# A change to a kernel

A Trainium2 kernel in Tile for eight cores. Each change is traced through the code before it is run; then its result is given, and at the end why.

## The inputs

From the reference program:

~~~python
D_MODEL = 1024
BATCH = 1
SEQ = 512
DEPTH = 1
N_MEM = 256
EPS = 1e-6
D_RNN = D_MODEL
LRU_BLOCKS = 8
LRU_BLOCK = D_RNN // LRU_BLOCKS
LRU_C = 8.0
CONV_W = 4
FOX_HEADS = 8
FOX_HEAD_DIM = D_MODEL // FOX_HEADS
D_FOX = FOX_HEADS * FOX_HEAD_DIM
Q_BLOCK = 128
MEM_HEADS = 4
MEM_HEAD_DIM = D_MODEL // MEM_HEADS
D_MEMATT = MEM_HEADS * MEM_HEAD_DIM
N_BRANCH = 3
D_FF = 4 * D_MODEL
OFF_LRU = 0
OFF_Q = OFF_LRU + D_RNN
OFF_K = OFF_Q + D_FOX
OFF_V = OFF_K + D_FOX
OFF_MQ = OFF_V + D_FOX
OFF_GATE = OFF_MQ + D_MEMATT
OFF_F = OFF_GATE + N_BRANCH * D_MODEL
N_IN = OFF_F + FOX_HEADS
kernel_name = 'hybrid_rglru_fox_memory_block'
_drawn_inputs = setup_float32
def setup_float32(seed: int = 0) -> dict:
    key = jax.random.key(0)
    ks = jax.random.split(key, 26)
    f32 = jnp.float32
    def nrm(k, shape, fan_in):
        return jax.random.normal(k, shape, f32) * (fan_in ** -0.5)
    def gain(k):
        return 1.0 + 0.02 * jax.random.normal(k, (DEPTH, D_MODEL), f32)
    def small(k, shape):
        return 0.01 * jax.random.normal(k, shape, f32)
    a_c = jax.random.uniform(ks[8], (DEPTH, D_RNN), f32, minval=0.9, maxval=0.999)
    a0 = a_c ** (1.0 / LRU_C)
    lru_lambda = jnp.log(a0) - jnp.log1p(-a0)
    return {
        'x': jax.random.normal(ks[0], (BATCH, SEQ, D_MODEL), f32),
        'mem': jax.random.normal(ks[1], (BATCH, N_MEM, D_MODEL), f32),
        'g_mix_pre': gain(ks[2]),
        'w_in': nrm(ks[3], (DEPTH, D_MODEL, N_IN), D_MODEL),
        'conv_w': nrm(ks[4], (DEPTH, CONV_W, D_RNN), CONV_W),
        'conv_b': small(ks[5], (DEPTH, D_RNN)),
        'w_r': nrm(ks[6], (DEPTH, LRU_BLOCKS, LRU_BLOCK, LRU_BLOCK), LRU_BLOCK),
        'b_r': small(ks[7], (DEPTH, LRU_BLOCKS, LRU_BLOCK)),
        'w_i': nrm(ks[9], (DEPTH, LRU_BLOCKS, LRU_BLOCK, LRU_BLOCK), LRU_BLOCK),
        'b_i': small(ks[10], (DEPTH, LRU_BLOCKS, LRU_BLOCK)),
        'lru_lambda': lru_lambda,
        'b_f': jax.random.uniform(ks[11], (DEPTH, FOX_HEADS), f32, minval=1.0, maxval=6.0),
        'g_mem': gain(ks[12]),
        'w_mem_kv': nrm(ks[13], (DEPTH, D_MODEL, 2 * D_MEMATT), D_MODEL),
        'b_gate': small(ks[14], (DEPTH, N_BRANCH, D_MODEL)),
        'w_pa': nrm(ks[15], (DEPTH, D_RNN, D_MODEL), D_RNN),
        'w_pb': nrm(ks[16], (DEPTH, D_FOX, D_MODEL), D_FOX),
        'w_pc': nrm(ks[17], (DEPTH, D_MEMATT, D_MODEL), D_MEMATT),
        'w_o': nrm(ks[18], (DEPTH, D_MODEL, D_MODEL), D_MODEL),
        'g_mix_post': gain(ks[19]),
        'g_mlp_pre': gain(ks[20]),
        'w_up': nrm(ks[21], (DEPTH, D_MODEL, D_FF), D_MODEL),
        'w_down': nrm(ks[22], (DEPTH, D_FF, D_MODEL), D_FF),
        'g_mlp_post': gain(ks[23]),
    }
def setup_float32(seed=0):
    import zlib
    import numpy as np
    out = dict(_drawn_inputs(seed))
    spreads = {}
    factors = {'g_mix_pre': 3.254,
     'b_r': 64.0,
     'b_i': 64.0,
     'g_mem': 8.0,
     'b_gate': 24.585,
     'g_mix_post': 10.343,
     'g_mlp_pre': 43.203,
     'g_mlp_post': 61.891,
     'conv_b': 8.0}
    for name, (base, spread) in spreads.items():
        noise = np.random.default_rng([zlib.crc32(name.encode()), seed]).standard_normal(out[name].shape)
        drawn = base * np.exp(spread * noise) if base else spread * noise
        out[name] = __import__('jax').numpy.asarray(drawn.astype(out[name].dtype))
    for name, factor in factors.items():
        out[name] = (out[name] * factor).astype(out[name].dtype)
    return out
def setup_inputs():
    return {k: jnp.asarray(v).astype(jnp.bfloat16) for k, v in setup_float32(0).items()}
~~~

## The kernel

This version passes the check below. Parts that the changes do not touch are left out, as marked.

~~~python
import math
import concourse.bass as bass
from concourse import mybir
BF = mybir.dt.bfloat16
F32 = mybir.dt.float32
A = mybir.AluOpType
ACT = mybir.ActivationFunctionType
AX = mybir.AxisListType
GROUPS = [list(range(8))]
ALL = ("core_a", "core_b", "hbm")
S = 512
D = 1024
KT = 8
EPS = 1e-6
OFF_Q, OFF_K, OFF_V, OFF_MQ, OFF_G, OFF_F = 1024, 2048, 3072, 4096, 5120, 8192
def input_shard_spec():
    return {
        "conv_w": (None, None, ALL),
        "conv_b": (None, ALL),
        "w_r": (None, ALL, None, None),
        "b_r": (None, ALL, None),
        "w_i": (None, ALL, None, None),
        "b_i": (None, ALL, None),
        "lru_lambda": (None, ALL),
        "b_f": (None, ALL),
        "b_gate": (None, None, ALL),
        "w_pa": (None, None, ALL),
        "w_pb": (None, None, ALL),
        "w_pc": (None, None, ALL),
        "w_up": (None, None, ALL),
        "w_down": (None, ALL, None),
    }
def kernel(tc, ins, outs):
# ... lines 34 to 41 stand in the diff
            mybir.DependencyInfo(mybir.DependencyClass.NoSync, mybir.DependencyReason.DATA),
            reason="order",
        )
    def hold(later, earlier):
        tc.add_manual_dep(
            later.ins, earlier.ins.name,
            mybir.DependencyInfo(mybir.DependencyClass.Sync, mybir.DependencyReason.DATA),
            reason="hold",
        )
    with tc.sbuf_pool(name="const", bufs=1) as cp, tc.sbuf_pool(name="wts", bufs=1) as wp, \
            tc.sbuf_pool(name="act", bufs=1) as ap, tc.sbuf_pool(name="tmp", bufs=2) as tp, \
            tc.psum_pool(name="ps", bufs=8) as pp:
        def psum(shape, dt=F32):
            return pp.tile(shape, dt, tag="b", name="psb")
        w_in = ins["w_in"][0]
        rowa = cp.tile([8, 128], BF, name="rowa")
        nc.scalar.dma_start(out=rowa[:], in_=ins["g_mix_pre"][0].rearrange("(k p) -> k p", p=128))
        xs = []
        for t in range(4):
            x_t = wp.tile([128, D], BF, tag="xin", bufs=6, name=f"x{t}")
            (nc.sync if t % 2 == 0 else nc.scalar).dma_start(out=x_t[:], in_=ins["x"][0][t * 128:(t + 1) * 128, :])
            xs.append(x_t)
        rows = cp.tile([32, 128], BF, name="rows")
        nc.vector.memset(rows[:], 0.0)
        vec_src = [
            (0, ins["g_mem"][0].rearrange("(k p) -> k p", p=128)),
            (8, ins["g_mlp_pre"][0].rearrange("(k p) -> k p", p=128)),
            (16, ins["conv_w"][0]),
            (20, ins["conv_b"][:, :]),
            (21, ins["b_r"][0]),
            (22, ins["b_i"][0]),
            (23, ins["lru_lambda"][:, :]),
            (24, ins["b_gate"][0]),
        ]
        bf_bc = cp.tile([128, 1], BF, name="bf_bc")
        def load_cols(name, off, n, src=None):
            w = wp.tile([128, KT, n], BF, name=name) if n != 128 else wp.tile([128, KT, n], BF, tag="w128", bufs=6, name=name)
            src = w_in if src is None else src
            nc.sync.dma_start(out=w[:], in_=src[:, bass.ds(off, n)].rearrange("(k p) n -> p k n", p=128))
            return w
        w_lru = load_cols("w_lru", sp_pid * 128, 128)
        w_vf = wp.tile([128, KT, 132], BF, name="w_vf")
        nc.sync.dma_start(out=w_vf[:, :, 0:128], in_=w_in[:, bass.ds(sp_pid * 128 + OFF_V, 128)].rearrange("(k p) n -> p k n", p=128))
        nc.sync.dma_start(out=w_vf[:, :, 128:129], in_=w_in[:, bass.ds(sp_pid + OFF_F, 1)].rearrange("(k p) n -> p k n", p=128))
        w_k = load_cols("w_k", sp_pid * 128 + OFF_K, 128)
        w_q = load_cols("w_q", sp_pid * 128 + OFF_Q, 128)
        mems = []
        for t in range(2):
            m_t = wp.tile([128, D], BF, tag="xin", bufs=6, name=f"mem{t}")
            nc.sync.dma_start(out=m_t[:], in_=ins["mem"][0][t * 128:(t + 1) * 128, :])
            mems.append(m_t)
        w_r = wp.tile([128, 128], BF, name="w_r")
        nc.sync.dma_start(out=w_r[:], in_=ins["w_r"][0, 0])
        w_i = wp.tile([128, 128], BF, name="w_i")
        nc.sync.dma_start(out=w_i[:], in_=ins["w_i"][0, 0])
        head = sp_pid // 2
        w_mk = load_cols("w_mk", head * 256, 256, ins["w_mem_kv"][0])
        w_mv = load_cols("w_mv", head * 256 + D, 256, ins["w_mem_kv"][0])
        w_mq = load_cols("w_mq", head * 256 + OFF_MQ, 256)
        w_g = [load_cols(f"w_g{i}", sp_pid * 128 + OFF_G + i * D, 128) for i in range(3)]
        w_pa, w_pb, w_pc = [wp.tile([128, KT, 128], BF, tag="w128", bufs=6, name=nm) for nm in ("w_pa", "w_pb", "w_pc")]
        xres = wp.tile([128, 2, 256], BF, name="xres")
        gpost = wp.tile([128, 256], BF, name="gpost")
        gfin = wp.tile([128, 256], BF, name="gfin")
        w_o = wp.tile([128, D], BF, name="w_o")
        w_up = wp.tile([128, KT, 512], BF, name="w_up")
        w_dn = wp.tile([128, 4, D], BF, name="w_dn")
        def load_p(after):
            l0 = nc.sync.dma_start(out=w_pa[:], in_=ins["w_pa"][0].rearrange("(p k) n -> p k n", k=8))
            hold(l0, after)
            nc.sync.dma_start(out=w_pb[:], in_=ins["w_pb"][0].rearrange("(p k) n -> p k n", k=8))
            nc.sync.dma_start(out=w_pc[:], in_=ins["w_pc"][0].rearrange("(k p) n -> p k n", p=128))
            nc.sync.dma_start(out=w_o[:], in_=ins["w_o"][0][bass.ds(sp_pid * 128, 128), :])
        def load_rowwise():
            for g in range(4):
                cs = slice(g * 256, (g + 1) * 256)
                nc.sync.dma_start(out=xres[32 * g:32 * g + 32, :, :],
                                  in_=ins["x"][0].rearrange("(h q) d -> q h d", h=2)[bass.ds(sp_pid * 32, 32), :, cs])
                nc.sync.dma_start(out=gpost[32 * g:32 * g + 32, :], in_=ins["g_mix_post"][0:1, cs].to_broadcast([32, 256]))
                nc.sync.dma_start(out=gfin[32 * g:32 * g + 32, :], in_=ins["g_mlp_post"][0:1, cs].to_broadcast([32, 256]))
        def load_mlp(after):
            for hh in range(4):
                l0 = nc.sync.dma_start(out=w_up[:, hh * 2:hh * 2 + 2, :],
                                       in_=ins["w_up"][0][hh * 256:(hh + 1) * 256, :].rearrange("(k p) n -> p k n", p=128))
                hold(l0, after)
            for hh in range(4):
                nc.sync.dma_start(out=w_dn[:, hh, :], in_=ins["w_down"][0][hh * 128:(hh + 1) * 128, :])
        nc.scalar.preload_act_table_set("natural_log_exp_and_others")
        ident = cp.tile([128, 128], BF, name="ident")
        nc.gpsimd.memset(ident[:], 0.0)
# ... lines 132 to 138 stand in the diff
        eps_t = cp.tile([128, 1], F32, name="eps_t")
        nc.gpsimd.memset(eps_t[:], EPS)
        lnh_t = cp.tile([128, 1], F32, name="lnh_t")
        nc.gpsimd.memset(lnh_t[:], math.log(0.5))
        posu = cp.tile([128, 512], BF, name="posu")
        nc.gpsimd.memset(posu[:], 1.0)
        nc.gpsimd.affine_select(out=posu[:, 0:128], in_=posu[:, 0:128], compare_op=A.is_ge, fill=0.0, base=0,
                                pattern=[[1, 128]], channel_multiplier=-1)
        maskp = cp.tile([128, 128], BF, name="maskp")
        nc.gpsimd.memset(maskp[:], 0.0)
        nc.gpsimd.affine_select(out=maskp[:], in_=maskp[:], compare_op=A.is_ge, fill=1e30, base=0,
                                pattern=[[-1, 128]], channel_multiplier=1)
        ya_all = ap.tile([128, 8, S], BF, name="ya_all")
        yc_all = ap.tile([128, 8, 2, 256], BF, name="yc_all")
        yb_all = [ap.tile([128, 8, 256], BF, name=f"yb_all{h}") for h in range(2)]
        ox = [ap.tile([128, 2, D], BF, name=f"ox{h}") for h in range(2)]
        u2a = [ap.tile([128, 8, 8, 32], BF, name=f"u2a{h}") for h in range(2)]
# ... lines 156 to 164 stand in the diff
                inc = cc.remote_dma_broadcast_einops(dst, src, remote_sem=sem, repeat=pat, sizes={"k": 8} if "(q k)" in pat else None)
                cc.wait_inc(sem, inc, acquire=[dst])
            pair_state = {}
            def a2a_pair(key, dst, src, t):
                if t == 0:
                    pair_state[key] = (next(sem_it), 0)
                sem, acc = pair_state[key]
                acc += cc.remote_dma_broadcast_einops(dst[:, t, :], src, remote_sem=sem, rearrange="R (S p) f -> S (R p) f")
# ... lines 173 to 178 stand in the diff
            ps_v = psum([128, 8], BF)
# ... lines 180 to 186 stand in the diff
                j2 = tp.tile([128, 512], BF, tag="junk2", name="junk2")
# ... lines 188 to 253 stand in the diff
                    t = tt * 2 + u
# ... lines 255 to 289 stand in the diff
            for t in range(2):
                for k in range(KT):
                    nc.tensor.transpose(ps_m[k // 4][:, k % 4, t, :], mems[t][:, k * 128:(k + 1) * 128], ident[:])
# ... lines 293 to 301 stand in the diff
                nc.tensor.matmul(ps_s[:, 0:n], qT[:, i * 128:(i + 1) * 128], kT[:, 0:n], start=True, stop=False)
                nc.tensor.matmul(ps_s[:, n - 128:n], ident[:], maskp[:], start=False, stop=True)
                lg = tp.tile([128, S], F32, tag="lg", name="lg")
                mn = tp.tile([128, 1], F32, tag="mn", name="mn")
# ... lines 306 to 317 stand in the diff
                    nc.tensor.transpose(pt[:, kb, :], p_tiles[i][:, kb * 128:(kb + 1) * 128], ident[:])
                nc.vector.tensor_copy(pT[:, 0:i + 1, i * 128:(i + 1) * 128], pt[:, 0:i + 1, :])
            def fox_pv(h):
                ps = psum([128, 256])
                for kb in range(2 * h + 2):
                    q0 = max(kb * 128, h * 256)
                    nc.tensor.matmul(ps[:, q0 - h * 256:], v_sb[:, kb, :], pT[:, kb, q0:h * 256 + 256],
# ... lines 325 to 378 stand in the diff
                    nc.tensor.matmul(ps[:], mT[:, k, mt * 128:(mt + 1) * 128], w_mv[:, k, :], start=(k == 0), stop=(k == KT - 1))
                nc.scalar.activation(mv[:, mt, :], ps[:], ACT.Copy, scale=rm[:, mt:mt + 1])
# ... lines 381 to 387 stand in the diff
                nc.scalar.activation(mqh[:, dt, :], ps[:], ACT.Copy, scale=1.0 / 16.0)
                nc.vector.scalar_tensor_tensor(out=mql[:, dt, :], in0=ps[:], scalar=1.0 / 16.0, in1=mqh[:, dt, :],
                                               op0=A.mult, op1=A.subtract)
            tg = ap.tile([128, 3, S], BF, name="tg")
            tanhs = []
            def gate(i, h):
                hs = slice(h * 256, h * 256 + 256)
                ps = proj_T(w_g[i], 0, lambda k: uT[:, k, hs], 256)
                zg = tp.tile([128, 256], F32, tag="zg", name="zg")
                nc.vector.tensor_tensor(out=zg[:], in0=ps[:], in1=rbc[:, hs], op=A.mult)
                tanhs.append(nc.scalar.activation(tg[:, i, hs], zg[:], ACT.Tanh, scale=0.5, bias=hb[:, 2 + i:3 + i]))
            mps = []
            mpT = ap.tile([128, 2, 256], BF, name="mpT")
            gate(0, 0)
            for qt in range(2):
                ps = psum([128, 256])
                qs = slice(qt * 128, (qt + 1) * 128)
                for dt in range(2):
                    nc.tensor.matmul(ps[:], mqh[:, dt, qs], mkT[:, dt, :], start=(dt == 0), stop=False)
                    nc.tensor.matmul(ps[:], mql[:, dt, qs], mkT[:, dt, :], start=False, stop=(dt == 1))
                mn = tp.tile([128, 2], F32, tag="mmn", name="mmn")
                nc.vector.reduce_max(out=mn[:, 0:1], in_=ps[:], axis=AX.X, negate=True)
                nc.vector.tensor_tensor(out=mn[:, 1:2], in0=mn[:, 0:1], in1=rq[:, qt:qt + 1], op=A.mult)
                p = tp.tile([128, 256], BF, tag="mp", name="mp")
                rs = tp.tile([128, 1], F32, tag="rs", name="rs")
                nc.scalar.activation(p[:], ps[:], ACT.Exp, scale=rq[:, qt:qt + 1], bias=mn[:, 1:2], accum_out=rs[:])
                rc = tp.tile([128, 1], F32, tag="rc", name="rc")
                nc.vector.reciprocal(rc[:], rs[:])
                nc.vector.tensor_scalar(out=p[:], in0=p[:], scalar1=rc[:], scalar2=None, op0=A.mult)
                mps.append(p)
            gate(1, 0)
            gate(2, 0)
            for qt in range(2):
                pt = psum([128, 2, 128], BF)
                for mt in range(2):
                    nc.tensor.transpose(pt[:, mt, :], mps[qt][:, mt * 128:(mt + 1) * 128], ident[:])
                nc.vector.tensor_copy(mpT[:, :, qt * 128:(qt + 1) * 128], pt[:])
            def proj_y(w, rhs):
                ps = psum([128, 256])
                for k in range(KT):
                    nc.tensor.matmul(ps[:], w[:, k, :], rhs(k), start=(k == 0), stop=(k == KT - 1))
                return ps
            def part(h, br):
                hs = slice(h * 256, h * 256 + 256)
                if br == 0:
                    return proj_y(w_pa, lambda k: ya_all[:, k, hs])
                if br == 1:
                    return proj_y(w_pb, lambda k: yb_all[h][:, k, :])
                return proj_y(w_pc, lambda k: yc_all[:, (k // 2) * 2 + h, k % 2, :])
            def gated(h, br, ps, name):
                hs = slice(h * 256, h * 256 + 256)
                m = tp.tile([128, 256], F32, tag=name, name=name)
                nc.vector.scalar_tensor_tensor(out=m[:], in0=tg[:, br, hs], scalar=1.0, in1=ps[:], op0=A.add, op1=A.mult)
                return m
            def merge_ab(h, m0):
                m1 = gated(h, 1, part(h, 1), "m1")
                nc.vector.tensor_tensor(out=m0[:], in0=m0[:], in1=m1[:], op=A.add)
            def merge_c(h, m0):
                m2 = gated(h, 2, part(h, 2), "m1")
                mg = tp.tile([128, 256], BF, tag="mg", name="mg")
                v = "c (s t q) -> c s t q"
                nc.vector.tensor_tensor(out=mg[:].rearrange("c (t s q) -> c s t q", t=2, q=16),
                                        in0=m0[:].rearrange(v, t=2, q=16), in1=m2[:].rearrange(v, t=2, q=16), op=A.add)
                return mg
            ycT = ap.tile([128, 2, 256], BF, name="ycT")
            for dt in range(2):
                ps = psum([128, 256])
                for mt in range(2):
                    nc.tensor.matmul(ps[:], mv[:, mt, dt * 128:(dt + 1) * 128], mpT[:, mt, :], start=(mt == 0), stop=(mt == 1))
                yc_cp = nc.scalar.copy(ycT[:, dt, :], ps[:])
            gather(yc_all[:].rearrange("p r d q -> p r (d q)"), ycT[:].rearrange("p d q -> p (d q)"))
            load_mlp(yc_cp)
            gmat = cp.tile([128, 4, 32], F32, name="gmat")
            for g in range(4):
                nc.vector.tensor_reduce(out=gmat[:, g, :], in_=ident[:].rearrange("p (g r) -> p r g", g=4), axis=AX.X, op=A.add)
            emat = cp.tile([128, 2, 32], BF, name="emat")
            esum = cp.tile([128, 16], F32, name="esum")
            nc.vector.memset(emat[:], 0.0)
            nc.vector.tensor_reduce(out=esum[:], in_=ident[:].rearrange("p (r m) -> p m r", m=16), axis=AX.X, op=A.add)
            nc.vector.tensor_copy(emat[:, 0, 0:16], esum[:])
            nc.vector.tensor_copy(emat[:, 1, 16:32], esum[:])
            def rowsum_rstd(src, scale, bias_ap=None):
                j = tp.tile([128, 256], BF, tag="jr", name="jr")
                ss = tp.tile([128, 1], F32, tag="ssr", name="ssr")
                nc.scalar.activation(j[:], src, ACT.Square, accum_out=ss[:])
                ps = psum([128, 1])
                nc.tensor.matmul(ps[:], gmat[:].rearrange("p g r -> p (g r)"), ss[:], start=True, stop=True)
                l = tp.tile([128, 1], F32, tag="rl", name="rl")
                i1 = nc.scalar.activation(l[:], ps[:], ACT.Ln, scale=scale, bias=eps_t[:])
                order(i1, post_ld)
                r = tp.tile([128, 1], F32, tag="rr", name="rr")
                if bias_ap is None:
                    nc.scalar.activation(r[:], l[:], ACT.Exp, scale=-0.5)
                else:
                    nc.scalar.activation(r[:], l[:], ACT.Exp, scale=-0.5, bias=bias_ap)
                return r
            hres = [ap.tile([128, 256], F32, name=f"hres{h}") for h in range(2)]
            def down_x(lhs, w, n, dst, h, t):
                yp = wp.tile([128, D], BF, tag="xin", bufs=6, name="yp")
                for c in range(2):
                    ps = psum([128, 512])
                    for ff in range(n):
                        nc.tensor.matmul(ps[:], lhs(ff), w(ff, c), start=(ff == 0), stop=(ff == n - 1))
                    if c == 0:
                        nc.scalar.copy(yp[:, 0:512], ps[:])
# ... lines 493 to 497 left out
            def fold(src):
                ps = psum([128, 256])
                for t in range(2):
                    for g in range(4):
                        nc.tensor.matmul(ps[32 * g:32 * g + 32, :], emat[:, t, :], src[:, t, g * 256:(g + 1) * 256],
                                         start=(t == 0), stop=(t == 1), tile_position=(0, 32 * g))
                return ps
            def row_sum(src):
                j = tp.tile([128, 256], BF, tag="jr", name="jr")
                ss = tp.tile([128, 1], F32, tag="ssr", name="ssr")
                nc.scalar.activation(j[:], src, ACT.Square, accum_out=ss[:])
                return ss
            def row_rstd(ss, scale, bias_ap=None):
                ps = psum([128, 1])
                nc.tensor.matmul(ps[:], gmat[:].rearrange("p g r -> p (g r)"), ss[:], start=True, stop=True)
                l = tp.tile([128, 1], F32, tag="rl", name="rl")
                i1 = nc.scalar.activation(l[:], ps[:], ACT.Ln, scale=scale, bias=eps_t[:])
                order(i1, post_ld)
                r = tp.tile([128, 1], F32, tag="rr", name="rr")
                if bias_ap is None:
                    nc.scalar.activation(r[:], l[:], ACT.Exp, scale=-0.5)
                else:
                    nc.scalar.activation(r[:], l[:], ACT.Exp, scale=-0.5, bias=bias_ap)
                return r
            def wo_norm(h):
# ... lines 523 to 525 left out
                r = row_rstd(ss, 0.25 / D, lnh_t[:])
                t = tp.tile([128, 256], F32, tag="ot", name="ot")
                nc.vector.scalar_tensor_tensor(out=t[:], in0=ps[:], scalar=r[:], in1=gpost[:], op0=A.mult, op1=A.mult)
                nc.vector.tensor_tensor(out=hres[h][:], in0=t[:], in1=xres[:, h, :], op=A.add)
                ss = row_sum(hres[h][:])
                yield
                r2 = row_rstd(ss, 1.0 / D)
                u2 = tp.tile([128, 256], BF, tag="u2", name="u2")
                nc.vector.tensor_scalar(out=u2[:], in0=hres[h][:], scalar1=r2[:], scalar2=None, op0=A.mult)
                yield
                pt = psum([128, 2, 128], BF)
                for ch in range(2):
                    nc.tensor.transpose(pt[:, ch, :], u2[:, ch * 128:(ch + 1) * 128], ident[:])
                u2t = tp.tile([128, 8, 32], BF, tag="u2t", name="u2t")
                for ch in range(2):
                    nc.vector.tensor_tensor(
                        out=u2t[:, ch::2, :], in0=pt[:, ch, :].rearrange("p (g r) -> p g r", g=4),
                        in1=gmlp[:, ch::2].unsqueeze(2).to_broadcast([128, 4, 32]), op=A.mult)
                gather(u2a[h][:].rearrange("p r k q -> p r (k q)"), u2t[:].rearrange("p k q -> p (k q)"))
                yield
            actT = [wp.tile([128, 4, 2, 128], BF, tag="xin", bufs=6, name=f"actT{h}") for h in range(2)]
            def mlp_up(h, ff):
                ps = psum([128, 256])
                for k in range(KT):
                    nc.tensor.matmul(ps[:], w_up[:, k, ff * 128:(ff + 1) * 128], u2a[h][:, :, k, :],
                                     start=(k == 0), stop=(k == KT - 1))
                rl = tp.tile([128, 256], BF, tag="rlu", name="rlu")
                nc.scalar.activation(rl[:], ps[:], ACT.Relu)
                v4 = rl[:].rearrange("p (s t q) -> p t s q", t=2, q=16)
                nc.vector.tensor_tensor(out=actT[h][:, ff].rearrange("p t (s q) -> p t s q", q=16), in0=v4, in1=v4, op=A.mult)
            def mlp_down(h, t):
                down_x(lambda ff: actT[h][:, ff, t, :], lambda ff, c: w_dn[:, ff, c * 512:(c + 1) * 512], 4, yx, h, t)
            def finish(h):
# ... lines 559 to 561 left out
                r = row_rstd(ss, 1.0 / D)
                t = tp.tile([128, 256], F32, tag="ot", name="ft")
                nc.vector.scalar_tensor_tensor(out=t[:], in0=ps[:], scalar=r[:], in1=gfin[:], op0=A.mult, op1=A.mult)
                fo = tp.tile([128, 256], BF, tag="fo", name="fo")
                nc.vector.tensor_tensor(out=fo[:], in0=t[:], in1=hres[h][:], op=A.add)
                gather(fall[h][:], fo[:])
# ... lines 568 to 581 left out
            post_ld = nc.scalar.preload_act_table_set("natural_log_exp_and_others")
            for th in tanhs:
                order(post_ld, th)
# ... lines 585 to 613 left out
~~~

## The check

Each version is built for the chip and then run in the instruction-level simulator with its race detector on. The run must end, and the outputs must be finite and agree with the reference within bounds. A version can fail by a data race, a semaphore race, a deadlock, NaN or inf, wrong values, a read of memory that it has not written, or a refusal by the build. The simulator fills memory that was never written with NaN and refuses most reads of bytes that still belong to an earlier tile. Tile gives a tile its slot at its first write; tiles of one tag take their slots in the order in which the code first writes them, while other ready work may be reordered; a deadlock over slots is found when the kernel is built. The race detector takes semaphore waits and drains, with what follows from them, as order. Queue order serves between TensorE's matmuls and transposes, except in the row-tile case below; on another engine it does not order a compute instruction's write after an earlier compute instruction's read, whatever the distance. It also counts as data races, when nothing orders them, two engines on one PSUM bank and 32-partition quadrant, reads included; two matmuls from different row tiles of one tiling mode into one bank and quadrant; and two Pool instructions in which different Q7 cores both read or both write the same 16 partitions, the cores being counted from each operand's start partition. A wait on an engine's compute instruction covers its earlier compute instructions. Most reads of SBUF or PSUM bytes last written under another tensor's name are refused, padding included.

## Change 1, to the kernel above

~~~diff
--- before.py
+++ after.py
@@ -34,8 +34,6 @@
     nc = tc.nc
     out = outs[0][0]
     sp_pid = nc.sync.partition_id()
-    pe_pid = nc.tensor.partition_id()
-    dv_pid = nc.vector.partition_id()
     def order(later, earlier):
         tc.add_manual_dep(
             later.ins, earlier.ins.name,
@@ -132,7 +130,6 @@
         nc.gpsimd.affine_select(out=ident[:], in_=ident[:], compare_op=A.not_equal, fill=1.0, base=0,
                                 pattern=[[-1, 128]], channel_multiplier=1)
         identf = cp.tile([128, 128], F32, name="identf")
-        nc.vector.tensor_copy(identf[:], ident[:])
         for n_v, (r0, src) in enumerate(vec_src):
             (nc.scalar if n_v in (2, 3, 4, 5) else nc.gpsimd).dma_start(out=rows[r0:r0 + src.shape[0], :], in_=src)
         nc.gpsimd.dma_start(out=bf_bc[:], in_=ins["b_f"][0:1, 0:1].to_broadcast([128, 1]))
@@ -156,9 +153,11 @@
         yx = [ap.tile([128, 2, D], BF, name=f"yx{i}") for i in range(2)]
         fall = [ap.tile([128, 8, 256], BF, name=f"fall{h}") for h in range(2)]
         shared = [ya_all, yc_all, *yb_all, *ox, *u2a, *yx, *fall]
-        PE = mybir.EngineType.PE
+        ET = mybir.EngineType
         with tc.collective(replica_groups=GROUPS, shared_outs=[b[:] for b in shared], sems=12) as cc, \
-                tc.manual_schedule(engines={PE}):
+                tc.manual_schedule(engines={ET.PE, ET.Activation, ET.DVE, ET.SP}):
+            dv_pid = nc.vector.partition_id()
+            pe_pid = nc.tensor.partition_id()
             sem_it = iter(cc.sems)
             def gather(dst, src, pat="R p f -> S p R f"):
                 sem = next(sem_it)
@@ -173,6 +172,22 @@
                 pair_state[key] = (sem, acc)
                 if t == 1:
                     cc.wait_inc(sem, acc, acquire=[dst[:]])
+            def proj_T(w, n0, rhs, n):
+                ps = psum([128, n])
+                for k in range(KT):
+                    nc.tensor.matmul(ps[:], w[:, k, n0:n0 + 128], rhs(k), start=(k == 0), stop=(k == KT - 1))
+                return ps
+            def rstd_cols(ssum, n, name):
+                r = cp.tile([128, n], F32, name=name)
+                nc.scalar.activation(r[:], ssum, ACT.Ln, scale=1.0 / D, bias=eps_t[:])
+                nc.scalar.activation(r[:], r[:], ACT.Exp, scale=-0.5)
+                return r
+            def bcast_rows(r, n):
+                ps = psum([128, n * 128])
+                for t in range(n):
+                    nc.tensor.matmul(ps[:, t * 128:(t + 1) * 128], r[:, t:t + 1].to_broadcast([128, 128]), identf[:],
+                                     start=True, stop=True)
+                return ps
             uT = ap.tile([128, KT, S], BF, name="uT")
             ssx = cp.tile([128, 2, 4], F32, name="ssx")
             ps_x = [psum([128, 2, 4, 128], BF) for _ in range(4)]
@@ -180,7 +195,8 @@
             nc.tensor.transpose(ps_v[:], rowa[:], ident[0:8, 0:8])
             gpre = cp.tile([128, 8], F32, name="gpre")
             nc.vector.tensor_copy(gpre[:], ps_v[:])
-            for t in range(4):
+            nc.vector.tensor_copy(identf[:], ident[:])
+            for t in (0, 2, 1, 3):
                 for k in range(KT):
                     nc.tensor.transpose(ps_x[k // 2][:, k % 2, t, :], xs[t][:, k * 128:(k + 1) * 128], ident[:])
                 j1 = tp.tile([128, 512], BF, tag="junk1", name="junk1")
@@ -188,66 +204,35 @@
                 nc.scalar.activation(j1[:], xs[t][:, 0:512], ACT.Square, accum_out=ssx[:, 0, t:t + 1])
                 nc.vector.tensor_tensor_reduce(out=j2[:], in0=xs[t][:, 512:], in1=xs[t][:, 512:], scale=1.0, scalar=0.0,
                                                op0=A.mult, op1=A.add, accum_out=ssx[:, 1, t:t + 1])
+            sx = cp.tile([128, 4], F32, name="sx")
+            nc.vector.tensor_tensor(out=sx[:], in0=ssx[:, 0, :], in1=ssx[:, 1, :], op=A.add)
             for k in range(KT):
                 src = ps_x[k // 2][:, k % 2].rearrange("p t q -> p (t q)")
                 if k in (1, 4, 6):
                     nc.scalar.activation(uT[:, k, :], src, ACT.Copy, scale=gpre[:, k:k + 1])
                 else:
                     nc.vector.tensor_scalar(out=uT[:, k, :], in0=src, scalar1=gpre[:, k:k + 1], scalar2=None, op0=A.mult)
-            def rstd_cols(ssum, n, name):
-                r = cp.tile([128, n], F32, name=name)
-                nc.scalar.activation(r[:], ssum, ACT.Ln, scale=1.0 / D, bias=eps_t[:])
-                nc.scalar.activation(r[:], r[:], ACT.Exp, scale=-0.5)
-                return r
-            def bcast_rows(r, n, name):
-                ps = psum([128, n * 128])
-                for t in range(n):
-                    nc.tensor.matmul(ps[:, t * 128:(t + 1) * 128], r[:, t:t + 1].to_broadcast([128, 128]), identf[:],
-                                     start=True, stop=True)
-                bc = ap.tile([128, n * 128], F32, name=name)
-                nc.scalar.copy(bc[:], ps[:])
-                return bc
-            def proj_T(w, n0, rhs, n):
-                ps = psum([128, n])
-                for k in range(KT):
-                    nc.tensor.matmul(ps[:], w[:, k, n0:n0 + 128], rhs(k), start=(k == 0), stop=(k == KT - 1))
-                return ps
+                if k == 4:
+                    rx = rstd_cols(sx[:], 4, "rx")
             full = lambda k: uT[:, k, :]
             ps_l = proj_T(w_lru, 0, full, S)
-            sx = cp.tile([128, 4], F32, name="sx")
-            nc.vector.tensor_tensor(out=sx[:], in0=ssx[:, 0, :], in1=ssx[:, 1, :], op=A.add)
-            rx = rstd_cols(sx[:], 4, "rx")
-            rbc = bcast_rows(rx, 4, "rbc")
+            ps_b = bcast_rows(rx, 4)
+            rbc = ap.tile([128, S], F32, name="rbc")
+            nc.scalar.copy(rbc[:], ps_b[:])
             ps_v = psum([128, 32], BF)
             nc.tensor.transpose(ps_v[:], rows[:], ident[0:32, 0:32])
             vec = cp.tile([128, 32], F32, name="vec")
             nc.vector.tensor_copy(vec[:], ps_v[:])
             gmem, gmlp = vec[:, 0:8], vec[:, 8:16]
             cw, cb, lam = vec[:, 16:20], vec[:, 20:21], vec[:, 23:24]
-            zp = ap.tile([128, 3 + S], F32, name="zp")
-            nc.vector.memset(zp[:, 0:3], 0.0)
-            nc.vector.tensor_tensor(out=zp[:, 3:], in0=ps_l[:], in1=rbc[:], op=A.mult)
-            tr = ap.tile([128, S], F32, name="tr")
-            ti = ap.tile([128, S], F32, name="ti")
-            xc = ap.tile([128, S], BF, name="xc")
-            nc.vector.tensor_scalar(out=tr[:], in0=zp[:, 3:], scalar1=cw[:, 3:4], scalar2=cb, op0=A.mult, op1=A.add)
-            nc.vector.scalar_tensor_tensor(out=ti[:], in0=zp[:, 2:2 + S], scalar=cw[:, 2:3], in1=tr[:], op0=A.mult, op1=A.add)
-            nc.vector.scalar_tensor_tensor(out=tr[:], in0=zp[:, 1:1 + S], scalar=cw[:, 1:2], in1=ti[:], op0=A.mult, op1=A.add)
-            nc.vector.scalar_tensor_tensor(out=xc[:], in0=zp[:, 0:S], scalar=cw[:, 0:1], in1=tr[:], op0=A.mult, op1=A.add)
-            hb = cp.tile([128, 5], F32, name="hb")
-            nc.vector.tensor_scalar(out=hb[:, 0:2], in0=vec[:, 21:23], scalar1=0.5, scalar2=None, op0=A.mult)
-            nc.vector.tensor_scalar(out=hb[:, 2:5], in0=vec[:, 24:27], scalar1=0.5, scalar2=None, op0=A.mult)
             sm = cp.tile([128, 8], F32, name="sm")
             nc.vector.tensor_scalar(out=sm[:, 0:1], in0=lam, scalar1=-1.0, scalar2=None, op0=A.mult)
             nc.vector.tensor_tensor(out=sm[:, 1:2], in0=sm[:, 0:1], in1=lam, op=A.max)
             nc.scalar.activation(sm[:, 2:3], sm[:, 1:2], ACT.Exp, scale=-1.0)
-            sp_ln = nc.scalar.activation(sm[:, 3:4], sm[:, 2:3], ACT.Ln, bias=1.0)
-            nc.vector.tensor_scalar(out=sm[:, 4:5], in0=sm[:, 0:1], scalar1=0.0, scalar2=-4.0, op0=A.max, op1=A.mult)
-            cn = cp.tile([128, 2], F32, name="cn")
-            nc.vector.scalar_tensor_tensor(out=cn[:, 0:1], in0=sm[:, 3:4], scalar=-4.0, in1=sm[:, 4:5], op0=A.mult, op1=A.add)
-            nc.vector.tensor_scalar(out=cn[:, 1:2], in0=cn[:, 0:1], scalar1=2.0, scalar2=None, op0=A.mult)
+            nc.scalar.activation(sm[:, 3:4], sm[:, 2:3], ACT.Ln, bias=1.0)
             v_sb = ap.tile([128, 4, 128], BF, name="v_sb")
             zf = ap.tile([128, 4], F32, name="zf")
+            ps_vf = []
             for tt in range(2):
                 ps = psum([128, 2, 130])
                 for u in range(2):
@@ -255,35 +240,50 @@
                     for k in range(KT):
                         nc.tensor.matmul(ps[:, u, 0:129], uT[:, k, t * 128:(t + 1) * 128], w_vf[:, k, 0:129],
                                          start=(k == 0), stop=(k == KT - 1))
+                ps_vf.append(ps)
+            def zf_evac(tt):
+                nc.vector.tensor_tensor(out=zf[:, tt * 2:tt * 2 + 2].unsqueeze(2), in0=ps_vf[tt][:, :, 128:129],
+                                        in1=rx[:, tt * 2:tt * 2 + 2].unsqueeze(2), op=A.mult)
+            def v_evac(tt):
                 for u in range(2):
                     t = tt * 2 + u
-                    nc.scalar.activation(v_sb[:, t, :], ps[:, u, 0:128], ACT.Copy, scale=rx[:, t:t + 1])
-                    nc.vector.tensor_scalar(out=zf[:, t:t + 1], in0=ps[:, u, 128:129], scalar1=rx[:, t:t + 1], scalar2=None, op0=A.mult)
+                    nc.scalar.activation(v_sb[:, t, :], ps_vf[tt][:, u, 0:128], ACT.Copy, scale=rx[:, t:t + 1])
+            zp = ap.tile([128, 3 + S], F32, name="zp")
+            nc.vector.memset(zp[:, 0:3], 0.0)
+            nc.vector.tensor_tensor(out=zp[:, 3:], in0=ps_l[:], in1=ps_b[:], op=A.mult)
+            tr = ap.tile([128, S], F32, name="tr")
+            ti = ap.tile([128, S], F32, name="ti")
+            xc = ap.tile([128, S], BF, name="xc")
+            nc.vector.tensor_scalar(out=tr[:], in0=zp[:, 3:], scalar1=cw[:, 3:4], scalar2=cb, op0=A.mult, op1=A.add)
+            zf_evac(0)
+            nc.vector.scalar_tensor_tensor(out=ti[:], in0=zp[:, 2:2 + S], scalar=cw[:, 2:3], in1=tr[:], op0=A.mult, op1=A.add)
+            v_evac(0)
+            zf_evac(1)
             lf = ap.tile([128, 6, 4], F32, name="lf")
             nc.vector.tensor_scalar(out=zf[:], in0=zf[:], scalar1=bf_bc[:], scalar2=None, op0=A.add)
-            nc.vector.tensor_scalar(out=lf[:, 0, :], in0=zf[:], scalar1=-1.0, scalar2=None, op0=A.mult)
-            nc.vector.tensor_tensor(out=lf[:, 1, :], in0=zf[:], in1=lf[:, 0, :], op=A.max)
+            nc.vector.scalar_tensor_tensor(out=lf[:, 1, :], in0=zf[:], scalar=-1.0, in1=zf[:], op0=A.mult, op1=A.max)
             nc.scalar.activation(lf[:, 2, :], lf[:, 1, :], ACT.Exp, scale=-1.0)
-            last_ln = nc.scalar.activation(lf[:, 3, :], lf[:, 2, :], ACT.Ln, bias=1.0)
+            nc.scalar.activation(lf[:, 3, :], lf[:, 2, :], ACT.Ln, bias=1.0)
+            v_evac(1)
+            nc.vector.scalar_tensor_tensor(out=tr[:], in0=zp[:, 1:1 + S], scalar=cw[:, 1:2], in1=ti[:], op0=A.mult, op1=A.add)
             nc.vector.scalar_tensor_tensor(out=lf[:, 4, :], in0=zf[:], scalar=0.0, in1=lf[:, 3, :], op0=A.min, op1=A.subtract)
             lhi = ap.tile([128, 4], BF, name="lhi")
+            llo = ap.tile([128, 4], BF, name="llo")
             nc.vector.tensor_copy(lhi[:], lf[:, 4, :])
-            nc.vector.tensor_tensor(out=lf[:, 5, :], in0=lf[:, 4, :], in1=lhi[:], op=A.subtract)
-            llo = ap.tile([128, 4], BF, name="llo")
-            nc.vector.tensor_copy(llo[:], lf[:, 5, :])
+            nc.vector.tensor_tensor(out=llo[:], in0=lf[:, 4, :], in1=lhi[:], op=A.subtract)
             qT = ap.tile([128, S], BF, name="qT")
             kT = ap.tile([128, S], BF, name="kT")
             ps_k = proj_T(w_k, 0, full, S)
             nc.vector.tensor_tensor(out=kT[:], in0=ps_k[:], in1=rbc[:], op=A.mult)
+            nc.vector.scalar_tensor_tensor(out=xc[:], in0=zp[:, 0:S], scalar=cw[:, 0:1], in1=tr[:], op0=A.mult, op1=A.add)
+            hb = cp.tile([128, 5], F32, name="hb")
+            nc.vector.tensor_scalar(out=hb[:, 0:2], in0=vec[:, 21:23], scalar1=0.5, scalar2=None, op0=A.mult)
+            nc.vector.tensor_scalar(out=hb[:, 2:5], in0=vec[:, 24:27], scalar1=0.5, scalar2=None, op0=A.mult)
+            nc.vector.tensor_scalar(out=sm[:, 4:5], in0=sm[:, 0:1], scalar1=0.0, scalar2=-4.0, op0=A.max, op1=A.mult)
+            cn = cp.tile([128, 2], F32, name="cn")
+            nc.vector.scalar_tensor_tensor(out=cn[:, 0:1], in0=sm[:, 3:4], scalar=-4.0, in1=sm[:, 4:5], op0=A.mult, op1=A.add)
+            nc.vector.tensor_scalar(out=cn[:, 1:2], in0=cn[:, 0:1], scalar1=2.0, scalar2=None, op0=A.mult)
             ps_q = proj_T(w_q, 0, full, S)
-            nc.vector.scalar_tensor_tensor(out=qT[:], in0=ps_q[:], scalar=-(128.0 ** -0.5), in1=rbc[:], op0=A.mult, op1=A.mult)
-            ps_c = psum([128, S])
-            for t in range(4):
-                for hl, lv in enumerate((lhi, llo)):
-                    nc.tensor.matmul(ps_c[:, t * 128:], lv[:, t:t + 1].to_broadcast([128, 128]), posu[:, 0:S - t * 128],
-                                     start=(t == 0 and hl == 0), stop=(t == 3 and hl == 1))
-            csum = ap.tile([128, S], F32, name="csum")
-            nc.scalar.copy(csum[:], ps_c[:])
             mT = ap.tile([128, KT, 256], BF, name="mT")
             ssm = cp.tile([128, 2], F32, name="ssm")
             ps_m = [psum([128, 4, 2, 128], BF) for _ in range(2)]
@@ -293,9 +293,31 @@
                 j1 = tp.tile([128, D], BF, tag="junk3", bufs=1, name="junk3")
                 nc.scalar.activation(j1[:], mems[t][:], ACT.Square, accum_out=ssm[:, t:t + 1])
             rm = rstd_cols(ssm[:], 2, "rm")
+            nc.scalar.preload_act_table_set("exp_and_others")
+            nc.vector.scalar_tensor_tensor(out=qT[:], in0=ps_q[:], scalar=-(128.0 ** -0.5), in1=rbc[:], op0=A.mult, op1=A.mult)
+            def mT_evac(ks, act):
+                for k in ks:
+                    src = ps_m[k // 4][:, k % 4].rearrange("p t q -> p (t q)")
+                    if act:
+                        nc.scalar.activation(mT[:, k, :], src, ACT.Copy, scale=gmem[:, k:k + 1])
+                    else:
+                        nc.vector.tensor_scalar(out=mT[:, k, :], in0=src, scalar1=gmem[:, k:k + 1], scalar2=None, op0=A.mult)
+            ps_c = psum([128, S])
+            for t in range(4):
+                for hl, lv in enumerate((lhi, llo)):
+                    nc.tensor.matmul(ps_c[:, t * 128:], lv[:, t:t + 1].to_broadcast([128, 128]), posu[:, 0:S - t * 128],
+                                     start=(t == 0 and hl == 0), stop=(t == 3 and hl == 1))
+            csum = ap.tile([128, S], F32, name="csum")
+            nc.scalar.copy(csum[:], ps_c[:])
+            ps_r = psum([128, S])
+            nc.tensor.matmul(ps_r[:], w_r[:], xc[:], start=True, stop=True)
+            ps_i = psum([128, S])
+            nc.tensor.matmul(ps_i[:], w_i[:], xc[:], start=True, stop=True)
+            mT_evac((0, 1, 2, 3, 4), False)
             pT = ap.tile([128, 4, S], BF, name="pT")
             ybT = ap.tile([128, S], BF, name="ybT")
             p_tiles = [None] * 4
+            p_rs = [None] * 4
             def fox_logits(i):
                 n = (i + 1) * 128
                 ps_s = psum([128, S])
@@ -306,12 +328,15 @@
                 nc.vector.tensor_tensor_reduce(out=lg[:, 0:n], in0=ps_s[:, 0:n], in1=csum[:, 0:n], scale=1.0, scalar=3e38,
                                                op0=A.add, op1=A.min, accum_out=mn[:])
                 p = tp.tile([128, S], BF, tag="p", bufs=4, name="p")
-                rs = tp.tile([128, 1], F32, tag="rs", name="rs")
+                rs = tp.tile([128, 1], F32, tag="rs", bufs=4, name="rs")
                 nc.scalar.activation(p[:, 0:n], lg[:, 0:n], ACT.Exp, scale=-1.0, bias=mn[:], accum_out=rs[:])
+                p_tiles[i], p_rs[i] = p, rs
+            def fox_scale(i):
+                n = (i + 1) * 128
+                p = p_tiles[i]
                 rc = tp.tile([128, 1], F32, tag="rc", name="rc")
-                nc.vector.reciprocal(rc[:], rs[:])
+                nc.vector.reciprocal(rc[:], p_rs[i][:])
                 nc.vector.tensor_scalar(out=p[:, 0:n], in0=p[:, 0:n], scalar1=rc[:], scalar2=None, op0=A.mult)
-                p_tiles[i] = p
             def fox_trans(i):
                 pt = psum([128, 4, 128], BF)
                 for kb in range(i + 1):
@@ -325,54 +350,42 @@
                                      start=(kb == 0), stop=(kb == 2 * h + 1))
                 nc.vector.tensor_copy(ybT[:, h * 256:h * 256 + 256], ps[:])
                 gather(yb_all[h][:], ybT[:, h * 256:h * 256 + 256], "R (q k) f -> S (R q) k f")
-            for i in range(4):
-                fox_logits(i)
-            for k in range(KT):
-                src = ps_m[k // 4][:, k % 4].rearrange("p t q -> p (t q)")
-                if k % 2 == 0:
-                    nc.scalar.activation(mT[:, k, :], src, ACT.Copy, scale=gmem[:, k:k + 1])
-                else:
-                    nc.vector.tensor_scalar(out=mT[:, k, :], in0=src, scalar1=gmem[:, k:k + 1], scalar2=None, op0=A.mult)
-            ps_r = psum([128, S])
-            nc.tensor.matmul(ps_r[:], w_r[:], xc[:], start=True, stop=True)
-            ps_i = psum([128, S])
-            nc.tensor.matmul(ps_i[:], w_i[:], xc[:], start=True, stop=True)
-            th1 = nc.scalar.activation(tr[:], ps_r[:], ACT.Tanh, scale=0.5, bias=hb[:, 0:1])
-            order(th1, last_ln)
-            order(th1, sp_ln)
-            th2 = nc.scalar.activation(ti[:], ps_i[:], ACT.Tanh, scale=0.5, bias=hb[:, 1:2])
-            order(th2, th1)
+            fox_logits(0)
+            fox_logits(1)
+            nc.scalar.activation(tr[:], ps_r[:], ACT.Tanh, scale=0.5, bias=hb[:, 0:1])
+            fox_scale(0)
+            fox_logits(2)
+            fox_scale(1)
+            mT_evac((5, 6, 7), True)
+            fox_logits(3)
+            nc.scalar.activation(ti[:], ps_i[:], ACT.Tanh, scale=0.5, bias=hb[:, 1:2])
+            fox_scale(2)
+            fox_scale(3)
             av = ap.tile([128, S], F32, name="av")
             a2 = ap.tile([128, S], F32, name="a2")
             thv = ap.tile([128, S], F32, name="thv")
+            nc.scalar.activation(a2[:], tr[:], ACT.Exp, scale=cn[:, 1:2], bias=cn[:, 1:2])
+            nc.scalar.activation(thv[:], tr[:], ACT.Tanh, scale=cn[:, 0:1], bias=cn[:, 0:1])
             nc.scalar.activation(av[:], tr[:], ACT.Exp, scale=cn[:, 0:1], bias=cn[:, 0:1])
-            nc.scalar.activation(a2[:], tr[:], ACT.Exp, scale=cn[:, 1:2], bias=cn[:, 1:2])
-            t3 = nc.scalar.activation(thv[:], tr[:], ACT.Tanh, scale=cn[:, 0:1], bias=cn[:, 0:1])
-            nc.vector.scalar_tensor_tensor(out=a2[:], in0=a2[:], scalar=1.0, in1=thv[:], op0=A.add, op1=A.mult)
-            nc.vector.scalar_tensor_tensor(out=ti[:], in0=ti[:], scalar=1.0, in1=xc[:], op0=A.add, op1=A.mult)
-            sq = nc.scalar.activation(a2[:], a2[:], ACT.Sqrt, scale=-1.0)
-            order(sq, t3)
-            order(sq, th2)
-            nc.vector.scalar_tensor_tensor(out=ti[:], in0=ti[:], scalar=0.5, in1=a2[:], op0=A.mult, op1=A.mult)
-            yaT = ap.tile([128, S], BF, name="yaT")
-            scan = nc.vector.tensor_tensor_scan(out=yaT[:], data0=av[:], data1=ti[:], initial=0.0, op0=A.mult, op1=A.add)
-            gather(ya_all[:], yaT[:], "R (q k) f -> S (R q) k f")
-            load_p(scan)
-            load_rowwise()
-            rmbc = bcast_rows(rm, 2, "rmbc")
             mqh = ap.tile([128, 2, 256], BF, name="mqh")
             mql = ap.tile([128, 2, 256], BF, name="mql")
             mkT = ap.tile([128, 2, 256], BF, name="mkT")
             mv = ap.tile([128, 2, 256], BF, name="mv")
             rq = cp.tile([128, 2], F32, name="rq")
-            nc.vector.tensor_copy(rq[:], rx[:, bass.ds((dv_pid % 2) * 2, 2)])
-            for dt in range(2):
-                ps = proj_T(w_mk, dt * 128, lambda k: mT[:, k, :], 256)
-                nc.vector.tensor_tensor(out=mkT[:, dt, :], in0=ps[:], in1=rmbc[:], op=A.mult)
-                if dt == 0:
-                    fox_trans(0)
-                    fox_trans(1)
+            rmb = bcast_rows(rm, 2)
+            rmbc = ap.tile([128, 256], F32, name="rmbc")
+            nc.vector.tensor_copy(rmbc[:], rmb[:])
+            ps = proj_T(w_mk, 0, lambda k: mT[:, k, :], 256)
+            nc.vector.tensor_tensor(out=mkT[:, 0, :], in0=ps[:], in1=rmbc[:], op=A.mult)
+            fox_trans(0)
+            fox_trans(1)
+            nc.vector.scalar_tensor_tensor(out=a2[:], in0=a2[:], scalar=1.0, in1=thv[:], op0=A.add, op1=A.mult)
+            ps = proj_T(w_mk, 128, lambda k: mT[:, k, :], 256)
             fox_pv(0)
+            nc.vector.tensor_tensor(out=mkT[:, 1, :], in0=ps[:], in1=rmbc[:], op=A.mult)
+            nc.vector.scalar_tensor_tensor(out=ti[:], in0=ti[:], scalar=1.0, in1=xc[:], op0=A.add, op1=A.mult)
+            nc.scalar.activation(a2[:], a2[:], ACT.Sqrt, scale=-1.0)
+            nc.scalar.preload_act_table_set("exp_and_others")
             for mt in range(2):
                 ps = psum([128, 256])
                 for k in range(KT):
@@ -381,7 +394,14 @@
                 if mt == 0:
                     fox_trans(2)
                     fox_trans(3)
+            nc.vector.scalar_tensor_tensor(out=ti[:], in0=ti[:], scalar=0.5, in1=a2[:], op0=A.mult, op1=A.mult)
+            yaT = ap.tile([128, S], BF, name="yaT")
+            scan = nc.vector.tensor_tensor_scan(out=yaT[:], data0=av[:], data1=ti[:], initial=0.0, op0=A.mult, op1=A.add)
+            gather(ya_all[:], yaT[:], "R (q k) f -> S (R q) k f")
             fox_pv(1)
+            load_p(scan)
+            load_rowwise()
+            nc.vector.tensor_copy(rq[:], rx[:, bass.ds((dv_pid % 2) * 2, 2)])
             q_off = (pe_pid % 2) * 256
             for dt in range(2):
                 ps = proj_T(w_mq, dt * 128, lambda k: uT[:, k, bass.ds(q_off, 256)], 256)
~~~

### Trace

**Step 1. The hunks in order.**
- `pe_pid` and `dv_pid` move inside the collective. The `identf` copy moves to just after the `gpre` copy.
- `manual_schedule` now covers PE, Activation, DVE and SP.
- `proj_T`, `rstd_cols` and `bcast_rows` move up. `bcast_rows` now returns its PSUM tile.
- The x transposes run t = 0, 2, 1, 3. `sx` moves before the `uT` copies, and `rx` is computed inside that loop at k = 4.
- `ps_b` is kept by name, `rbc` is copied from it, and `zp` reads `ps_l` and `ps_b`.
- The v/f projection keeps both tiles in `ps_vf`, with `zf_evac` and `v_evac` interleaved into the conv. `lf` is shortened.
- `kT`, `xc`, `hb`, `cn`, `qT`, `ps_c`, `ps_r` and `ps_i` are reordered. `mT_evac` is split between engines, and table preloads are added.
- `fox_scale` is split from `fox_logits`, and tag `rs` gets `bufs=4`.
- The LRU tail, `rmbc`, `mkT`, the scan, `load_p` and `rq` are reordered, and the `order` calls there go.

**Step 2. Moved helpers and identity.** Could `identf` be read before it is written? `nc.vector.tensor_copy(identf[:], ident[:])` is issued before the transposes of x, and its first reader is `bcast_rows(rx, 4)`, much later. `dv_pid` is first used at `rq`, and `pe_pid` at `q_off`. Both are defined above.

**Step 3. x loop and rx.** The trips are t = 0, 2, 1, 3. Each writes `ps_x[k // 2][:, k % 2, t, :]` and the two `ssx` columns, so all four columns exist before `sx`. On ACT the order is k = 1, k = 4, then Ln and Exp for `rx`, then k = 6. `rx` needs `sx`, which DVE issued earlier. Bank j holds k = 2j and 2j+1, so banks 0, 2 and 3 are read by both DVE and ACT. These are accesses to one tile, and Tile orders a same-bank pair of two engines. No cycle and no race comes from this.

**Step 4. PSUM slots under program order.** Eight slots share tag `b`. Could a first write need a slot that is freed only by later code? Counts of live tiles at each first write:
- first `ps_v` plus four `ps_x`: 5
- `ps_l`, `ps_b`, second `ps_v`: 3
- `ps_vf[0]`, `ps_vf[1]` with `ps_l` and `ps_b`: 4
- `ps_k`: 1, since `zp` and both `v_evac` calls precede it
- `ps_q`, then `ps_m` twice: 3
- `ps_c`, with `ps_q` already read by `qT`: 3
- `ps_r`: 3, then `ps_i`: 4
- `ps_s` for i = 0: `ps_m[1]`, `ps_r`, `ps_i`, `ps_s`: 4; for i = 2 `ps_r` is already read

The later `rmb`, `mk`, `pt` and `pv` tiles are short-lived. The count never approaches 8, so no slot deadlock appears here.

**Step 5. SBUF tags.** `rs` of trip 0 is read by `fox_scale(0)`, after `fox_logits(1)`. With trips 0 and 1 live, two are held; after that at most two again. `p` has four buffers for four tiles. The memory branch asks for tag `rs` without `bufs=4`; how the builder treats the two counts is unknown and is not rested on. `mn` and `lg` end inside their own call. `w_pa`, `w_pb` and `w_pc` take the `w128` slots of `w_lru`, `w_k` and `w_q`, whose last matmuls are far above `load_p(scan)`.

**Step 6. The zp product.** The changed line is `nc.vector.tensor_tensor(out=zp[:, 3:], in0=ps_l[:], in1=ps_b[:], op=A.mult)`. Where do the operands live? `ps_l = proj_T(w_lru, 0, full, S)` returns `psum([128, 512])`. `ps_b = bcast_rows(rx, 4)` now returns `psum([128, 512])` too. Both are full fp32 banks, and both are tensor inputs. The old line had `in1=rbc[:]`, an SBUF tile.

Is that legal for VectorE? The Trainium skill's PSUM page says that a VectorE instruction may take at most one tensor input from PSUM, and that with two the second reads as zeros with no error. The exceptions are pointer scalars and the two match pairs. `tensor_tensor` is neither, and `ps_b` is a streamed tensor of 512 columns.

Does `rbc` rescue it? `nc.scalar.copy(rbc[:], ps_b[:])` is a separate copy that only `kT`, `qT` and the gates read; `zp` does not.

**Step 7. What follows from it.** With `in1` as zeros, `zp[:, 3:]` is 0 in all 512 columns, and `zp[:, 0:3]` is 0 from the memset. Then `tr = 0 * cw3 + cb`, and the three further taps add 0, so `xc` equals `cb` at every position. `ps_r` and `ps_i` become constant along the sequence, and `yaT` no longer depends on x. Everything is finite: the `Sqrt` argument still comes from tanh and exp of finite numbers. `ya_all` feeds `part(h, 0)`, one of three branches summed into `merge_ab`, so the output moves by far more than rounding. `conv_b` has a spread of about 0.08, against a conv output of order one, so the lost branch is not small.

**Step 8. ACT and tables.** All Ln uses before the first preload, namely `rx`, `sm[:, 3:4]`, `lf[:, 3, :]` and `rm`, are issued above `preload_act_table_set("exp_and_others")`. The functions after it are Exp, Tanh and Copy, then Sqrt followed by a second preload. A load is placed before an activation that needs one. ACT program order replaces the removed `order` calls.

**Step 9. Conv, gates and evacuations.** `zf_evac` reads one PSUM input, and `rx` is in SBUF, with shapes [128, 2, 1]. `lf[:, 1, :]` is max(-zf, zf), as before. `lf[:, 0, :]` and `lf[:, 5, :]` are no longer written and no longer read. `hb` and `cn` are written on DVE before the Tanh and Exp that read them. `tr` is overwritten by Tanh only after `ps_r`, which needs `xc`, the last reader of the old `tr`.

**Step 10. Memory branch and loads.** `rmbc` is copied to SBUF first, so both `mkT` products have one PSUM input. `mT` columns 0–4 come from DVE and 5–7 from ACT, all before `w_mk`. `hold(l0, after)` points at `scan`, issued above. `rq` is written before the memory logits read it.

**Step 11. Weighing.** Order, slots and table sets hold in the printed lines. The `zp` product breaks an operand rule on every schedule. A builder refusal is possible, but the rule as stated speaks of a silent zero, so finite wrong values are the likelier form. A simulator that does not model the limit would let it pass. The forecast is wrong values.

Verdict before the run: it gives wrong values (chance of passing: 27 in 100).

### Result

The version was refused by the build.

~~~text
AssertionError: tensor_tensor: in0 and in1 cannot both be in PSUM; an instruction reads at most one non-scalar input from PSUM (copy one to SBUF first)
~~~

## Trying a fix

Step 6 already found this fault. The message's in0 and in1 are ps_l and ps_b in the product written to zp[:, 3:]: two streamed PSUM inputs where one is allowed. The patch gives in1 the SBUF copy rbc, issued above; the other printed PSUM products already have an SBUF partner.

~~~diff
--- before.py
+++ after.py
@@ -251,5 +251,5 @@
             zp = ap.tile([128, 3 + S], F32, name="zp")
             nc.vector.memset(zp[:, 0:3], 0.0)
-            nc.vector.tensor_tensor(out=zp[:, 3:], in0=ps_l[:], in1=ps_b[:], op=A.mult)
+            nc.vector.tensor_tensor(out=zp[:, 3:], in0=ps_l[:], in1=rbc[:], op=A.mult)
             tr = ap.tile([128, S], F32, name="tr")
             ti = ap.tile([128, S], F32, name="ti")
~~~

rbc is a [128, 512] F32 copy of the same values, so the operand rule is met and the arithmetic is that of the passing kernel. The product waits for the ScalarE copy issued above it, which needs no later DVE work, and PSUM tile lifetimes stay short. The refusal stopped the build early, so a later fault may remain: tag rs asks for bufs=4 at one place and the default at another. A pass is likelier than not. Chance of passing: 77 in 100.

The patched version was refused by the build.

~~~text
AssertionError: In a pool, same tags must have the same bufs, align_bytes and offset, but bufs 2 != 4 or align_bytes 32 != 32 or offset None != None for rs
~~~

### A second try, on top of the first

The first try's cause was right: the build now gets past the two-PSUM refusal, and another fault that it hid shows. Tag rs is asked for twice in pool tp. In fox_logits the change gave rs bufs=4; the memory branch's rs, in the loop over qt, names no count and takes the pool's default bufs=2. The message's 2 and 4 are these two counts; align_bytes 32 and offset None agree. The added bufs=4 set it off, because a tag has one count in a pool. A repair must make the two equal. Dropping the 4 would undo a line of the change, so the memory branch's rs is given bufs=4. Every other repeated tag at the printed places, such as rc, xin, w128 and ot, already agrees with itself.

~~~diff
--- before.py
+++ after.py
@@ -430,5 +430,5 @@
                 nc.vector.tensor_tensor(out=mn[:, 1:2], in0=mn[:, 0:1], in1=rq[:, qt:qt + 1], op=A.mult)
                 p = tp.tile([128, 256], BF, tag="mp", name="mp")
-                rs = tp.tile([128, 1], F32, tag="rs", name="rs")
+                rs = tp.tile([128, 1], F32, tag="rs", bufs=4, name="rs")
                 nc.scalar.activation(p[:], ps[:], ACT.Exp, scale=rq[:, qt:qt + 1], bias=mn[:, 1:2], accum_out=rs[:])
                 rc = tp.tile([128, 1], F32, tag="rc", name="rc")
~~~

Both uses of rs now name four buffers, so the tag's counts match. Six tiles pass through four slots, and the fifth and sixth follow fox_scale(0) and fox_scale(1), which free theirs, so no wait cycle forms. The space added is two [128, 1] F32 slots. What remains is a fault met only later, in slots, races or values under program order on four engines; left-out lines could also hold one. A pass is likelier than not. Chance of passing: 80 in 100.

The patched version passed the check.

The run confirms that the two patches together pass the check; the patched version was not run on a chip. They cure both faults: `in1` is an SBUF tile, and tag `rs` has one count. Given up is the direct read of `ps_b` by the `zp` product. That `rs` needs four slots is not shown, since Step 5 finds two live at a time. The second try's "A repair must make the two equal" is too strict: by the message the rule binds tiles of one tag, so a tag of its own for the memory branch's tile would also meet it. The printed code shows no other place to mend.

## Why change 1 failed

Two build rules decide the case. The first message allows one non-scalar PSUM input per instruction, and the Trainium skill's PSUM page sets the same limit for VectorE. Before the change, `bcast_rows` ended with `nc.scalar.copy(bc[:], ps[:])` and returned that SBUF tile. The builder asserts while it makes the instruction, so schedule, slots and values play no part.

The second rule, from the second message, is that all tiles of one tag in a pool must agree in `bufs`, `align_bytes` and `offset`; here only `bufs` differs. Before the change both uses of the tag left the count to the pool's default. The first refusal hid this one, because `zp` stands above `fox_logits` and the build stopped there.

The trace in hindsight. Step 6 found the line and the rule, but step 11 chose the wrong consequence: "the rule as stated speaks of a silent zero, so finite wrong values are the likelier form." That assumed that a limit described as raising no error goes unchecked by the builder. Both operands are tiles from `pp`, fixed in memory space when the instruction is made, so the case is decidable while building. Step 11 named a refusal as possible and then ranked it below. Step 7's chain from zeros to `yaT` therefore describes a run that never takes place.

Step 5 saw the second fault and left it open: "how the builder treats the two counts is unknown and is not rested on." The second run shows that the builder refuses them, so a build refusal had two grounds in the printed code.

Step 8 miscounts: `preload_act_table_set("natural_log_exp_and_others")` near the top is the first preload, so the `exp_and_others` load after `rm` is the second. The Ln uses it lists stand between those two, so its conclusion about them survives. Its list of what follows is also incomplete: it leaves out the later `post_ld` load of `natural_log_exp_and_others` and the Ln in `row_rstd`, which is ordered behind that load. Step 7 is also wrong that three branches are summed into `merge_ab`: that function adds only branch 1 to `m0`, and `merge_c` adds branch 2. None of these slips changes the verdict.

To carry over. When a helper that used to return an SBUF copy is changed to return its PSUM tile, recheck each VectorE instruction that reads the result for a second streamed PSUM input. Since both memory spaces are known at build time, expect the builder to refuse it. When a change sets `bufs` on one tile of a tag, look for every other tile of that tag in the pool, and give it the same count or a tag of its own. The same holds for `align_bytes` and `offset`.
